# A change to a kernel

A Trainium2 kernel in Tile for eight cores. Each change is traced through the code before it is run; then its result is given, and at the end why.

## The inputs

From the reference program:

~~~python
D_MODEL = 1024
BATCH = 1
SEQ = 1024
DEPTH = 2
CHUNK = 64
EPS = 1e-6
HEAD_DV = 64
RWKV_WIDTH = D_MODEL // 2
RWKV_HEADS = RWKV_WIDTH // HEAD_DV
RWKV_N = HEAD_DV
RWKV_DECAY_LORA = 64
RWKV_AAA_LORA = 64
RWKV_MV_LORA = 32
RWKV_GATE_LORA = 128
RWKV_GN_EPS = 64e-5
GLA_WIDTH = D_MODEL // 4
GLA_HEADS = GLA_WIDTH // HEAD_DV
GLA_DK = HEAD_DV // 2
GLA_GATE_LORA = 16
GLA_GATE_TAU = 16.0
RET_WIDTH = D_MODEL - RWKV_WIDTH - GLA_WIDTH
RET_HEADS = RET_WIDTH // HEAD_DV
RET_DK = HEAD_DV // 2
ROPE_BASE = 10000.0
MIX_WIDTH = RWKV_WIDTH + GLA_WIDTH + RET_WIDTH
IN_SIZES = (RWKV_WIDTH, RWKV_WIDTH, RWKV_WIDTH,
            GLA_HEADS * GLA_DK, GLA_HEADS * GLA_DK, GLA_WIDTH, GLA_WIDTH,
            RET_HEADS * RET_DK, RET_HEADS * RET_DK, RET_WIDTH, RET_WIDTH)
D_IN = sum(IN_SIZES)
D_FF = -(-8 * D_MODEL // (3 * 256)) * 256
kernel_name = 'hymba_rwkv7_gla_retnet_adaln_trunk'
~~~

The reference program's inputs, by name, type and shape, before any split over the cores:

~~~text
x: bfloat16 [1, 1024, 1024]
c: bfloat16 [1, 1024]
ada_w: bfloat16 [2, 1024, 6144]
ada_b: bfloat16 [2, 6144]
norm1_g: bfloat16 [2, 1024]
norm2_g: bfloat16 [2, 1024]
w_in: bfloat16 [2, 1024, 3072]
w_out: bfloat16 [2, 1024, 1024]
rk_mu_rkv: bfloat16 [2, 3, 512]
rk_mu_x: bfloat16 [2, 3, 1024]
rk_w0: bfloat16 [2, 512]
rk_w1: bfloat16 [2, 1024, 64]
rk_w2: bfloat16 [2, 64, 512]
rk_a0: bfloat16 [2, 512]
rk_a1: bfloat16 [2, 1024, 64]
rk_a2: bfloat16 [2, 64, 512]
rk_g1: bfloat16 [2, 1024, 128]
rk_g2: bfloat16 [2, 128, 512]
rk_k_k: bfloat16 [2, 512]
rk_k_a: bfloat16 [2, 512]
rk_r_k: bfloat16 [2, 8, 64]
rk_ln_g: bfloat16 [2, 512]
rk_ln_b: bfloat16 [2, 512]
rk_mu_v: bfloat16 [1, 1024]
rk_v0: bfloat16 [1, 512]
rk_v1: bfloat16 [1, 1024, 32]
rk_v2: bfloat16 [1, 32, 512]
gla_a1: bfloat16 [2, 1024, 16]
gla_a2: bfloat16 [2, 16, 128]
gla_ab: bfloat16 [2, 128]
gla_ln_g: bfloat16 [2, 64]
ffn_w_gate: bfloat16 [2, 1024, 2816]
ffn_w_up: bfloat16 [2, 1024, 2816]
ffn_w_down: bfloat16 [2, 2816, 1024]
norm_f_g: bfloat16 [1024]
~~~

## The kernel

This version passes the check below. Parts that the changes do not touch are left out, as marked.

~~~python
import ml_dtypes
import numpy as np
import concourse.bass as bass
from concourse import mybir
BF = mybir.dt.bfloat16
F32 = mybir.dt.float32
AF = mybir.ActivationFunctionType
OP = mybir.AluOpType
ALL = [list(range(8))]
D, S, T, L = 1024, 1024, 128, 2
EPS = 1e-6
GN_EPS = 64e-5
# ... lines 13 to 18 left out
def _consts():
# ... lines 20 to 22 left out
    parts = {}
# ... lines 24 to 66 left out
    rope = np.stack([cos, sin], axis=0).astype(np.float32)
    sel = np.zeros((8, 128, 16), np.float32)
# ... lines 69 to 73 left out
class InOrder:
    def __init__(self, tc, eng, dep):
        self.tc, self.eng, self.dep, self.on, self.last = tc, eng, dep, False, None
    def __getattr__(self, name):
# ... lines 78 to 80 left out
        def call(*a, **k):
            i = f(*a, **k)
            if hasattr(i, "ins"):
                if self.on and self.last is not None:
                    self.tc.add_manual_dep(i.ins, self.last.ins.name, self.dep, reason="program order")
# ... lines 86 to 88 left out
def kernel(tc, ins, outs):
    nc = tc.nc
    NOSYNC = mybir.DependencyInfo(mybir.DependencyClass.NoSync, mybir.DependencyReason.DATA)
    V, A, P, G = InOrder(tc, nc.vector, NOSYNC), InOrder(tc, nc.scalar, NOSYNC), InOrder(tc, nc.tensor, NOSYNC), nc.gpsimd
# ... lines 93 to 101 left out
    with es:
        cpool = es.enter_context(tc.tile_pool(name="const", bufs=1))
        wring = es.enter_context(tc.tile_pool(name="wring", bufs=11))
        lpool = es.enter_context(tc.tile_pool(name="lora", bufs=1))
        apool = es.enter_context(tc.tile_pool(name="act", bufs=1))
        wk = es.enter_context(tc.tile_pool(name="wk", bufs=2))
        pp = es.enter_context(tc.tile_pool(name="ps", bufs=7, space=bass.MemoryType.PSUM))
        pk = es.enter_context(tc.tile_pool(name="pk", bufs=1, space=bass.MemoryType.PSUM))
        def psum(dt=F32):
# ... lines 111 to 117 stand in the diff
        def work(shape, dt, name, bufs=None):
            tag = share.get(name, name)
            b = 2 if tag in ("ob0", "ob1", "sht") else bufs
            return wk.tile(shape, dt, name=name, tag=tag, bufs=b)
        def bc(ap, n):
            return ap.unsqueeze(2).to_broadcast([ap.shape[0], ap.shape[1], n])
        def bm(ap, n):
            return ap.unsqueeze(1).to_broadcast([ap.shape[0], n, ap.shape[1]])
        def v4(ap):
            return ap.rearrange("p (m t) -> p m t", t=128)
# ... lines 128 to 136 left out
        def act_phase(name, after=()):
            ld = A.preload_act_table_set(name)
            for u in after:
                tc.add_manual_dep(ld.ins, u.ins.name, NOSYNC, reason="table order")
            for u in phase["users"]:
                tc.add_manual_dep(ld.ins, u.ins.name, NOSYNC, reason="table order")
            phase.update(set=name, load=ld, users=[])
        def act(out, in_, func, **kw):
            assert SETS[func] == phase["set"]
            i = A.activation(out, in_, func, **kw)
            tc.add_manual_dep(i.ins, phase["load"].ins.name, NOSYNC, reason="table order")
            phase["users"].append(i)
            return i
        NLE, SIL = "natural_log_exp_and_others", "silu_and_others"
        dmas = []
        depth = [4]
        def wload(out, in_):
            ins_ = nc.sync.dma_start(out=out, in_=in_)
            if len(dmas) >= depth[0]:
                tc.add_manual_dep(
                    ins_.ins, dmas[-depth[0]].ins.name,
                    mybir.DependencyInfo(mybir.DependencyClass.Sync, mybir.DependencyReason.DATA),
                    reason="bound the loads in flight",
# ... lines 160 to 164 left out
        def cc(k, a=0, n=None):
            o, w = coff[k]
            return cb[:, o + a:o + a + (n or w)]
        ident = cc("ident")
        rows = [cpool.tile([128, 128], BF, name="rows%d" % i) for i in range(2)]
# ... lines 170 to 174 left out
        rope = cpool.tile([128, 2, 128], F32, name="rope")
        sel = cpool.tile([128, 16], F32, name="sel")
        PR = {}
# ... lines 178 to 214 left out
                t = wring.tile([128, 4, 768], BF, name="wr", tag="wr")
# ... lines 216 to 220 left out
            t = wring.tile([128, 8, n], BF, name="wr", tag="wr")
# ... lines 222 to 228 left out
        def load_lora(l):
            after = dmas[-1] if dmas else None
            def lload(out, in_):
# ... lines 232 to 234 left out
                tc.add_manual_dep(i.ins, after.ins.name, NOSYNC, reason="behind the loads that are needed first")
            c1 = lpool.tile([128, 8, 304], BF, name="lc1")
# ... lines 237 to 269 left out
        mod = [cpool.tile([128, 48], F32, name="mod%d" % l) for l in range(L)]
        modm = [cpool.tile([128, 6], F32, name="modm%d" % l) for l in range(L)]
        def gather(dst, src, pat):
            with tc.collective(replica_groups=ALL, shared_outs=[dst], sems=1) as c:
                inc = c.remote_dma_broadcast_einops(dst, src, remote_sem=c.sems[0], repeat=pat)
                c.wait_inc(c.sems[0], inc, acquire=[dst])
        def ada_mm(l, tiles, js=range(6), ps=None):
# ... lines 277 to 300 left out
        xh = cpool.tile([128, 8], F32, name="xh")
        ps = psum(BF)
# ... lines 303 to 307 left out
        ps = psum()
# ... lines 309 to 319 left out
        def rms():
# ... lines 321 to 324 left out
            rs = work([128, 129], F32, "rs", 1)
# ... lines 326 to 342 left out
        def halo_stat(rs):
            sq = sqt[0]
            V.tensor_mul(sq[:, :, 0], xh[:], xh[:])
            ps = psum()
            for k in range(8):
                P.matmul(ps[:, 0:1], cc("mean"), sq[:, k, 0:1], start=(k == 0), stop=(k == 7))
            act(rs[:, 0:1], ps[:, 0:1], AF.Ln, bias=epsc[:, 0:1])
            act(rs[:, 0:1], rs[:, 0:1], AF.Exp, scale=-0.5)
        def halo_h(h, rs, s, sh):
            t = work([128, 8], F32, "hh", 1)
            V.scalar_tensor_tensor(t[:], xh[:], rs[:, 0:1], s[:], OP.mult, OP.mult)
            V.tensor_add(t[:], t[:], sh)
            V.tensor_scalar(h[:, :, 0], t[:], sel[:, 8:9], None, OP.mult)
# ... lines 356 to 359 left out
        for l in range(L):
            if l == 0:
                act_phase(NLE)
            rs = rms()
# ... lines 364 to 366 left out
            s1 = scales(l, "n1", 1)
            h = norm_to_h(rs, s1, mod[l][:, 0:8])
            dg = work([128, 4, 64], F32, "dg", 1)
            c1, wa2, g2, vg2 = lw
            dh = work([128, 8, 128], BF, "dh", 1)
            def wcol(c, k, n=128):
                t = win[c // 512]
                return t[:, k, c % 512:c % 512 + n]
            def proj(ps, c):
                for k in range(8):
                    P.matmul(ps, wcol(c, k), h[:, k, 1:129], start=(k == 0), stop=(k == 7))
            def kproj(hf):
                ps = psum()
                for m2 in range(2):
                    for k in range(8):
                        P.matmul(ps[:, m2 * 129 + 1:m2 * 129 + 129], wcol(512 + (hf * 2 + m2) * 128, k), h[:, k, 1:129], start=(k == 0), stop=(k == 7), skip_group_check=True)
                return ps
            def shift_mu(i, name):
                mu = prow(l, "mur", 4, 4 * i)
# ... lines 386 to 469 stand in the diff
            gg = apool.tile([128, 4, 128], BF, name="gg", tag="gg")
            sil = apool.tile([128, 4, 128], BF, name="sil", tag="sil")
            ge = apool.tile([128, 3], F32, name="ge", tag="ge")
# ... lines 473 to 479 stand in the diff
                na = work([128, 128], F32, "na", 1)
                A.activation(z[:], psz[:, 0:128], AF.Identity, bias=prow(l, "ab"))
# ... lines 482 to 492 stand in the diff
                V.tensor_sub(gsc[:, 2:3], bcum[:, 127:128], bcum[:, 63:64])
                V.tensor_scalar(gsc[:, 3:4], bcum[:, 63:64], 1.0 / 16, None, OP.mult)
                ng = work([128, 1], F32, "ng", 1)
                V.tensor_scalar(ng[:], bcum[:, 63:64], -1.0 / 16, None, OP.mult)
                ep = work([128, 128], F32, "gep", 1)
                em = work([128, 128], F32, "gem", 1)
                act(ep[:], bcum[:], AF.Exp, scale=1.0 / 16, bias=ng[:])
                act(em[:], bcum[:], AF.Exp, scale=-1.0 / 16, bias=gsc[:, 3:4])
                act(ge[:], gsc[:, 0:3], AF.Exp, scale=1.0 / 16)
                st["ep"], st["em"] = ep, em
            def gla_qk():
# ... lines 504 to 509 stand in the diff
                ep, em = st["ep"], st["em"]
                V.scalar_tensor_tensor(gq[:, 0, :], psq[:, 0:128], sc, ep[:], OP.mult, OP.mult)
                V.scalar_tensor_tensor(gq[:, 1, :], psq[:, 0:128], sc, em[:], OP.mult, OP.mult)
                V.tensor_mul(gk[:, 0, :], psq[:, 128:256], em[:])
                V.tensor_mul(gk[:, 1, :], psq[:, 128:256], ep[:])
                for u in range(2):
                    G.tensor_mul(gq4[u][:], bm(gq[:, u, :], 4), bc(cc("hm"), 128))
                st["gk"] = gk
            def val(gi):
                c = (1792, 2560)[gi]
# ... lines 520 to 527 stand in the diff
                proj(psq[:, 0:128], 2304)
                proj(psq[:, 128:256], 2432)
# ... lines 530 to 537 stand in the diff
                t1 = st["t1"]
                t2 = work([128, 2, 128], F32, "rt2", 1)
                V.tensor_mul(t2[:], psw2[:, 0:256].rearrange("p (a t) -> p a t", a=2), bm(rope[:, 1, :], 2))
                rot = work([128, 2, 128], BF, "rot", 1)
                kd = work([128, 128], BF, "kd", 1)
                q4 = work([128, 4, 128], BF, "q4r", 1)
                G.tensor_add(rot[:], t1[:], t2[:])
                G.tensor_mul(kd[:], rot[:, 1, :], cf[:, 640:768])
                G.tensor_mul(q4[:], bm(rot[:, 0, :], 4), bc(cc("hm"), 128))
                G.tensor_mul(qi[:], q4[:], bm(cf[:, 512:640], 4))
                st["rot"], st["kd"], st["q4"] = rot, kd, q4
            def gla_kv():
# ... lines 550 to 560 left out
            def ret_kv():
# ... lines 562 to 571 left out
            def gla_att():
                att = []
                for u, mk in ((0, "gml"), (1, "gmu")):
                    psa_ = psum()
                    P.matmul(psa_[:], st["gk"][:, u, :], gq4[u][:].rearrange("p h t -> p (h t)"), start=True, stop=True)
                    t = work([128, 4, 128], BF, "attg%d" % u, 1)
                    V.tensor_mul(t[:], v4(psa_[:]), bm(cc(mk), 4))
                    att.append(t)
                st["att"] = att
            def ret_att():
                psr = psum()
                P.matmul(psr[:], st["rot"][:, 1, :], st["q4"][:].rearrange("p h t -> p (h t)"), start=True, stop=True)
                attr = work([128, 512], BF, "attr", 1)
                V.tensor_mul(attr[:], psr[:], cf[:, 0:512])
                st["attr"] = attr
# ... lines 587 to 600 left out
            def gates(gi):
                if gi == 0:
                    st["gps"] = psum()
                proj(st["gps"][:, gi * 128:gi * 128 + 128], (2048, 2176, 2816, 2944)[gi])
            def gate_e():
                e = work([128, 512], F32, "sge", 1)
                act(e[:], st["gps"][:], AF.Exp, scale=-1.0)
                st["gcp"] = work([128, 512], BF, "gcp", 1)
                A.copy(st["gcp"][:], st["gps"][:])
                return e
            def gate_sil(e):
# ... lines 612 to 617 stand in the diff
            kkr = work([128, 4, 128], F32, "kkr", 1)
            kkp = prow(l, "rk_k_k", 4)
            kks = work([128, 512], BF, "kks", 1)
            for m in range(4):
# ... lines 622 to 629 stand in the diff
            lc = work([128, 4, 129], F32, "lc", 1)
# ... lines 631 to 639 stand in the diff
            epr = work([128, 4, 129], F32, "epr", 1)
            emr = work([128, 4, 128], F32, "emr", 1)
            elt = apool.tile([128, 4], F32, name="elt", tag="elt")
            act(rn[:], rn[:], AF.Ln, scale=float(2.0 ** 30))
            act(rn[:], rn[:], AF.Exp, scale=-0.5, bias=epsc[:, 2:3])
# ... lines 645 to 650 stand in the diff
            kf = work([128, 4, 128], F32, "kf", 1)
            G.tensor_scalar(ta[:], ta[:], 0.5, 0.5, OP.mult, OP.add)
            for m in range(4):
                G.tensor_scalar(kf[:, m, :], ta[:, m, :], kap[:, m:m + 1], hk[:, m:m + 1], OP.mult, OP.add)
            G.tensor_mul(kf[:], kx[:], kf[:])
            ar = apool.tile([128, 4, 2, 128], BF, name="ar", tag="ar")
            bet = work([128, 4, 128], BF, "bet", 1)
            kap_t = work([128, 4, 128], BF, "kapt", 1)
            V.tensor_mul(kkr[:], kkr[:], rn[:].rearrange("p (m t) -> p m t", t=128))
            V.tensor_mul(ta[:], ta[:], emr[:])
# ... lines 661 to 667 stand in the diff
            aup = [aup_[:, g] for g in range(2)]
            for g in range(2):
                sl = slice(64 * g, 64 * g + 64)
                ps = psum()
                for m in range(4):
                    P.matmul(ps[:, m * 128:(m + 1) * 128], ar[sl, m, 0, :], bet[sl, m, :], start=True, stop=True, tile_position=(64 * g, 0))
                V.tensor_mul(aab[g][:], v4(ps[:]), bm(cc("m2"), 4))
            vtok = apool.tile([128, 8, 64], BF, name="vtok", tag="vtok")
# ... lines 676 to 696 stand in the diff
                for m in range(4):
                    P.transpose(pst[:, m * 128:(m + 1) * 128], ar[:, m, 0, :] if kind == "a" else src[:, m, :], ident)
                pv_ = pst[:, 0:512].rearrange("p (h f) -> p h f", f=64)
                if kind == "a":
                    A.activation(rhs[:, :, 0:64], pv_, AF.Copy, scale=-1.0)
                else:
                    A.copy({"v": vtok, "b": btok, "k": ktok}[kind][:], pv_)
            def akv():
                psv = psum()
                for hh in range(8):
                    P.matmul(psv[:, hh * 64:(hh + 1) * 64], aup[hh % 2][:, 2, hh // 2, :], vtok[:, hh, :], start=True, stop=True)
# ... lines 708 to 713 stand in the diff
                P.matmul(psb[:], cc("bsum"), bon[:].rearrange("p m t -> p (m t)"), start=True, stop=True)
                st["psb"] = psb
            def bonus_v():
                psb = st["psb"]
# ... lines 718 to 729 stand in the diff
                    f()
            tt, gt = [None, None], [None, None]
            o1s = []
            for g in range(2):
                o1 = work([128, 4, 128], BF, "ob%d" % g, 2)
                V.tensor_mul(o1[:], aab[g][:], bm(cc("o1"), 4))
                ps = psum()
                P.matmul(v4(ps[:]), ident, bm(ident, 4), start=True, stop=True, skip_group_check=True)
                for q in range(4):
                    P.matmul(ps[:, q * 128:(q + 1) * 128], o1[:, q, :], ident, start=False, stop=True, skip_group_check=True)
                gt[g] = work([128, 4, 128], BF, "gt%d" % g, 1)
                A.copy(gt[g][:], v4(ps[:]))
                o1s.append(o1)
# ... lines 743 to 772 stand in the diff
            else:
                t = work([128, 4, 128], F32, "vd", 1)
                G.tensor_sub(t[:], vfirst[:], vv[:])
                G.tensor_mul(t[:], t[:], sv[:])
# ... lines 777 to 783 stand in the diff
            for li, b in enumerate((2, 4, 8, 16, 32)):
                mask = par(bm(cc("o%d" % b), 4), b, 1)
                for g in range(2):
# ... lines 787 to 789 left out
                    V.tensor_mul(par(pz[g][li][:], b, 1), ps[:, 0:256].rearrange("p (q c u) -> p q c u", q=4, u=b), mask)
                run(plans[li][0])
                for g in range(2):
                    pz_ = pz[g][li]
# ... lines 794 to 813 left out
            wu = apool.tile([128, 8, 128], BF, name="wu", tag="wu")
            wuv = wu[:].rearrange("p (q g) t -> p g q t", g=2)
            for g in range(2):
# ... lines 817 to 819 left out
                (A.copy if g else V.tensor_copy)(wuv[:, g], v4(ps[:]))
# ... lines 821 to 823 left out
            wo = [load_cols(ins["w_out"][l], c * 512, 512) for c in range(2)]
            gall = [work([128, 8, 64], F32, "gall%d" % u, 1) for u in range(2)]
            P.on = V.on = True
            def prefix(a, b):
# ... lines 828 to 833 stand in the diff
            P.matmul(psN[:, 0:256], cc("zero"), cb[:, 0:256], start=True, stop=True, skip_group_check=True)
            for hh in range(8):
                p0, m = 64 * (hh % 2), hh // 2
                P.matmul(psM[p0:p0 + 64, m * 64:m * 64 + 64], wu[:, hh, 0:64], btok[:, hh, :], start=True, stop=True, tile_position=(0, p0))
                P.matmul(psN[p0:p0 + 64, m * 64:m * 64 + 64], ktok[:, hh, :], vtok[:, hh, :], start=False, stop=False, tile_position=(0, p0), skip_group_check=True)
                P.matmul(psN[p0:p0 + 64, m * 64:m * 64 + 64], btok[:, hh, :], wu[:, hh, 64:128], start=False, stop=True, tile_position=(0, p0), skip_group_check=True)
            A.copy(ex[:, 256:512], psN[:, 0:256])
            for m in range(4):
# ... lines 842 to 847 stand in the diff
            for u in range(2):
# ... lines 849 to 866 stand in the diff
            bg = work([128, 4, 128], F32, "bg", 1)
            def carry(j):
                ps = psum()
                for hh in range(8):
                    p0, m = 64 * (hh % 2), hh // 2
                    P.matmul(ps[p0:p0 + 64, m * 64:m * 64 + 64], exa[p0:p0 + 64, j, m * 64:m * 64 + 64],
# ... lines 873 to 888 stand in the diff
            A.activation(osq[:, 0:256], pso[:, 0:256], AF.Square)
            sili = gate_sil(ge_)
            psQ = psum()
            P.matmul(psQ[:].rearrange("p (m t) -> p m t", t=128), ident, ar[:, :, 1, :], start=True, stop=True, skip_group_check=True)
            for hh in range(8):
                p0, m, g = 64 * (hh % 2), hh // 2, hh % 2
# ... lines 895 to 920 stand in the diff
            act(rst[:], psg[:], AF.Ln, bias=epsc[:, 0:1])
            act(rst[:], rst[:], AF.Exp, scale=-0.5)
            carry(6)
            for i in (
                sili,
                G.tensor_mul(lg[:], gg[:], bc(prow(l, "rk_ln_g", 4), 128)),
                G.tensor_add(bg[:], st["bf"][:], bc(prow(l, "rk_ln_b", 4), 128)),
                G.tensor_mul(bg[:], bg[:], gg[:]),
            ):
                tc.add_manual_dep(i.ins, first.ins.name, NOSYNC, reason="behind the wait for the states")
# ... lines 931 to 933 left out
            for hh in range(8):
                p0, m = 64 * (hh % 2), hh // 2
# ... lines 936 to 967 left out
            rs = rms()
# ... lines 969 to 979 left out
            for j2 in range(11):
                t = wring.tile([128, 2, 8, 256], BF, name="wr", tag="wr")
                depth[0] = 2 if j2 < 5 else 4
                ld = wload(t[:, 0], wg[:, :, j2 * 256:(j2 + 1) * 256])
                if j2 == 5:
                    tc.add_manual_dep(ld.ins, exi.ins.name, mybir.DependencyInfo(mybir.DependencyClass.Sync, mybir.DependencyReason.DATA),
                                      reason="the exchange of the states goes first")
# ... lines 987 to 1004 left out
                t = wring.tile([128, 4, 1024], BF, name="wr", tag="wr")
# ... lines 1006 to 1014 left out
            if l == 0:
# ... lines 1016 to 1018 left out
                xla = work([128, 8, 8], F32, "xla", 1)
                gather(xla[:], xl[:], "R p f -> S p R f")
                win = load_win(1, (1, 0, 2, 3, 4, 5))
        rs = rms()
        nf = prow(1, "nf", 8)
        ob = work([128, 8, 128], BF, "obf", 1)
        ot = work([128, 1024], BF, "ot", 1)
        oall = []
        for hf in range(2):
# ... lines 1028 to 1032 left out
            oall.append(wring.tile([128, 8, 512], BF, name="oall%d" % hf, tag="wr"))
        with tc.collective(replica_groups=ALL, shared_outs=[oall[0][:], oall[1][:]], sems=2) as c:
            incs = [c.remote_dma_broadcast_einops(oall[hf][:], ot[:, hf * 512:(hf + 1) * 512], remote_sem=c.sems[hf], repeat="R p f -> S p R f") for hf in range(2)]
            for hf in range(2):
                c.wait_inc(c.sems[hf], incs[hf], acquire=[oall[hf][:]])
        for hf in range(2):
            nc.sync.dma_start(out=outs[0][0, :, hf * 512:(hf + 1) * 512].rearrange("(r p) f -> p r f", p=128), in_=oall[hf][:])
~~~

## The check

Each version is built for the chip and then run in the instruction-level simulator with its race detector on. The run must end, and the outputs must be finite and agree with the reference within bounds. A version can fail by a data race, a semaphore race, a deadlock, NaN or inf, wrong values, a read of memory that it has not written, or a refusal by the build. The simulator fills memory that was never written with NaN and refuses most reads of bytes that still belong to an earlier tile. Tile gives a tile its slot at its first write; tiles of one tag take their slots in the order in which the code first writes them, while other ready work may be reordered; a deadlock over slots is found when the kernel is built.

## Change 1, to the kernel above

~~~diff
--- before.py
+++ after.py
@@ -111,7 +111,7 @@
             return pp.tile([128, 512 if dt == F32 else 1024], dt, name="ps", tag="ps")
         share = {
             "xt": "s1", "yr": "s1", "lc": "s1", "vd": "s2", "rn": "s2", "xrow": "s3", "kf": "s4", "lg": "tw", "bg": "ta", "tg": "gep", "orb": "qkb", "s0": "rot", "gall0": "kx", "gall1": "ta", "gs": "kd", "rst": "s4",
-            "dh": "s3", "kks": "s3", "ot": "s3", "obf": "rr",
+            "dh": "s3", "kks": "kapt", "ot": "s3", "obf": "rr",
             "bon": "s5", "yb": "s5", "attr": "s1", "ysq": "s6", "attg0": "s6", "osq": "s7", "attg1": "s7", "sg": "sht",
             "rt1": "sht", "rt2": "sht", "pl0": "ob0", "pl1": "ob1", "y0": "kkr", "emr": "tw", "sge": "epr", "sve": "s3", "gcp": "gcpt",
         }
@@ -386,84 +386,26 @@
                 om = work([128, 4], F32, name + "om", 1)
                 V.tensor_scalar(om[:], mu, -1.0, 1.0, OP.mult, OP.add)
                 return mu, om
-            def shifted(i, name):
-                mu, om = shift_mu(i, name)
-                out = work([128, 4, 128], F32, name, 1)
+            def sh_mm(i):
+                out = []
                 for hf in range(2):
                     ps = psum()
                     for m2 in range(2):
-                        m = hf * 2 + m2
                         for k in range(8):
-                            P.matmul(ps[:, m2 * 129:m2 * 129 + 129], wcol(i * 512 + m * 128, k), h[:, k, :], start=(k == 0), stop=(k == 7))
-                    for m2 in range(2):
-                        m = hf * 2 + m2
-                        A.activation(out[:, m, :], ps[:, m2 * 129 + 1:m2 * 129 + 129], AF.Copy, scale=om[:, m:m + 1])
-                        V.scalar_tensor_tensor(out[:, m, :], ps[:, m2 * 129:m2 * 129 + 128], mu[:, m:m + 1], out[:, m, :], OP.mult, OP.add)
+                            P.matmul(ps[:, m2 * 129:m2 * 129 + 129], wcol(i * 512 + (hf * 2 + m2) * 128, k), h[:, k, :], start=(k == 0), stop=(k == 7))
+                    out.append(ps)
+                return out
+            def sh_mix(name, pss, mu, om):
+                out = work([128, 4, 128], F32, name, 1)
+                for m in range(4):
+                    ps, c = pss[m // 2], (m % 2) * 129
+                    A.activation(out[:, m, :], ps[:, c + 1:c + 129], AF.Copy, scale=om[:, m:m + 1])
+                    V.scalar_tensor_tensor(out[:, m, :], ps[:, c:c + 128], mu[:, m:m + 1], out[:, m, :], OP.mult, OP.add)
                 return out
             def lora1s(ps, a, n, first):
                 sl = slice(0, 1) if first else slice(1, 128)
                 for k in range(8):
                     P.matmul(ps[:, sl], lcm[:, k, a:a + n], dh[:, k, sl], start=False, stop=(k == 7), skip_group_check=True)
-            l1 = work([128, 128], BF, "l1", 1)
-            l2 = work([128, 128], BF, "l2", 1)
-            l3 = work([128, 128], BF, "l3", 1)
-            ps1, ps2, ps3 = psum(), psum(), psum()
-            parts = [(ps1[:, 0:128], 0, 128), (ps2[:, 0:128], 128, 128), (ps3[0:48, 0:128], 256, 48) if l == 1 else (ps3[32:48, 0:128], 288, 16)]
-            for k in range(8):
-                for ps, a, n in parts:
-                    P.matmul(ps, c1[:, k, a:a + n], h[:, k, 1:129], start=(k == 0), stop=(k == 7), skip_group_check=True)
-            mu, om = shift_mu(1, "kx")
-            if l == 1:
-                xm = work([128, 8, 8], F32, "xm", 1)
-                xmi = V.tensor_mul(xm[:], xla[:], bc(sel[:, 0:8], 8))
-                V.tensor_reduce(xh[:], xm[:].rearrange("p r f -> p f r"), mybir.AxisListType.X, OP.add)
-                halo_stat(rs)
-            else:
-                halo_h(h, rs, s1, mod[l][:, 0:8])
-            act_phase(SIL)
-            V.tensor_sub(dh[:, :, 1:128], h[:, :, 1:128], h[:, :, 2:129])
-            if l == 1:
-                halo_h(h, rs, s1, mod[l][:, 0:8])
-            V.tensor_sub(dh[:, :, 0:1], h[:, :, 0:1], h[:, :, 1:2])
-            def lora2_bias(bias, a=0):
-                ps = psum()
-                ri, o, _ = PR[bias]
-                for m in range(4):
-                    P.matmul(ps[:, m * 128:(m + 1) * 128], rows[ri][:], ident[:, o + a + m:o + a + m + 1].to_broadcast([128, 128]), start=m == 0, stop=False, skip_group_check=True)
-                return ps
-            def lora2(w, p0, p1, src, ps=None):
-                first = ps is None
-                if first:
-                    ps = psum()
-                for m in range(4):
-                    P.matmul(ps[:, m * 128:(m + 1) * 128], w[p0:p1, m * 128:(m + 1) * 128], src[p0:p1, :], start=first, stop=True, skip_group_check=not first)
-                return ps
-            psw = lora2_bias("rk_w0", 4 * l)
-            psa = lora2_bias("rk_a0", 4 * l)
-            lora1s(ps1[:, 0:128], 0, 128, False)
-            kps = [kproj(0), kproj(1)]
-            kx = work([128, 4, 128], F32, "kx", 1)
-            for m in range(4):
-                A.activation(kx[:, m, :], kps[m // 2][:, (m % 2) * 129 + 1:(m % 2) * 129 + 129], AF.Copy, scale=om[:, m:m + 1])
-            lora1s(ps1[:, 0:128], 0, 128, True)
-            act(l1[0:64, :], ps1[0:64, 0:128], AF.Tanh)
-            A.copy(l1[64:128, :], ps1[64:128, 0:128])
-            for m in range(4):
-                ps = kps[m // 2]
-                for k in range(8):
-                    P.matmul(ps[:, (m % 2) * 129:(m % 2) * 129 + 1], wcol(512 + m * 128, k), h[:, k, 0:1], start=(k == 0), stop=(k == 7), skip_group_check=True)
-            pz_ = apool.tile([128, 2, 5, 4, 128], BF, name="pz", tag="exa")
-            for g in range(2):
-                for i in range(5):
-                    mi = G.memset(pz_[:, g, i], 0.0)
-                    if l == 1:
-                        tc.add_manual_dep(mi.ins, xmi.ins.name, mybir.DependencyInfo(mybir.DependencyClass.Sync, mybir.DependencyReason.DATA),
-                                          reason="the halo exchange comes first")
-            pz = [[pz_[:, g, i] for i in range(5)] for g in range(2)]
-            def sigt(ps, name):
-                t = work([128, 4, 128], F32, name, 1)
-                act(t[:], v4(ps[:]), AF.Tanh, scale=0.5)
-                return t
             ex = apool.tile([128, 512], BF, name="ex", tag="ex")
             ex2 = apool.tile([128, 130], BF, name="ex2", tag="ex2")
             exb = apool.tile([128, 8, 130], BF, name="exb", tag="exb")
@@ -473,7 +415,7 @@
             qi = apool.tile([128, 4, 128], BF, name="qi", tag="qi")
             gq4 = [apool.tile([128, 4, 128], BF, name="gq4%d" % u, tag="gq4%d" % u) for u in range(2)]
             st = {}
-            def gla_z():
+            def gla_z1():
                 psz = psum()
                 P.matmul(psz[:, 0:128], vg2[32:48, 0:128], l3[32:48, :], start=True, stop=True, tile_position=(32, 0))
                 z = work([128, 128], F32, "z", 1)
@@ -482,11 +424,12 @@
                 V.scalar_tensor_tensor(na[:], z[:], -1.0, z[:], OP.mult, OP.min)
                 act(na[:], na[:], AF.Exp)
                 act(na[:], na[:], AF.Ln, bias=1.0)
-                V.scalar_tensor_tensor(z[:], z[:], 0.0, na[:], OP.min, OP.subtract)
-                st["z"] = z
-            def gla_exp():
+                st["z"], st["na"] = z, na
+            def gla_z2():
+                z = st["z"]
+                V.scalar_tensor_tensor(z[:], z[:], 0.0, st["na"][:], OP.min, OP.subtract)
                 bcum = work([128, 128], F32, "bcum", 1)
-                V.tensor_tensor_scan(bcum[:], cc("scan", 0, 128), st["z"][:], 0.0, OP.mult, OP.add)
+                V.tensor_tensor_scan(bcum[:], cc("scan", 0, 128), z[:], 0.0, OP.mult, OP.add)
                 gsc = work([128, 4], F32, "gsc", 1)
                 V.tensor_copy(gsc[:, 0:1], bcum[:, 63:64])
                 V.tensor_copy(gsc[:, 1:2], bcum[:, 127:128])
@@ -504,6 +447,9 @@
                 psq = psum()
                 proj(psq[:, 0:128], 1536)
                 proj(psq[:, 128:256], 1664)
+                st["gpsq"] = psq
+            def gla_qk2():
+                psq = st["gpsq"]
                 gq = work([128, 2, 128], BF, "gq", 1)
                 gk = work([128, 2, 128], BF, "gk", 1)
                 sc = 32.0 ** -0.5
@@ -520,8 +466,10 @@
                 ps = psum()
                 for k in range(8):
                     P.matmul(ps[:, 0:256], h[:, k, 1:129], wcol(c, k, 256), start=(k == 0), stop=(k == 7))
+                st["vps%d" % gi] = ps
+            def val2(gi):
                 t = apool.tile([128, 256], BF, name="vt%d" % gi, tag="vt%d" % gi)
-                A.copy(t[:], ps[:, 0:256])
+                A.copy(t[:], st["vps%d" % gi][:, 0:256])
                 st["vt%d" % gi] = t
             def ret_qk():
                 psq = psum()
@@ -530,8 +478,10 @@
                 qk = work([128, 256], BF, "qkb", 1)
                 A.copy(qk[:], psq[:, 0:256])
                 t1 = work([128, 2, 128], F32, "rt1", 1)
-                V.tensor_mul(t1[:], psq[:, 0:256].rearrange("p (a t) -> p a t", a=2), bm(rope[:, 0, :], 2))
+                st["rpsq"] = psq
                 st["qk"], st["t1"] = qk, t1
+            def ret_qk2():
+                V.tensor_mul(st["t1"][:], st["rpsq"][:, 0:256].rearrange("p (a t) -> p a t", a=2), bm(rope[:, 0, :], 2))
             def ret_rope():
                 psw2 = psum()
                 P.matmul(psw2[:, 0:256], cc("swap"), st["qk"][:], start=True, stop=True)
@@ -612,6 +562,75 @@
                 act(e[:], e[:], AF.Ln, bias=1.0)
                 act(e[:], e[:], AF.Exp, scale=-1.0)
                 return G.tensor_mul(sil[:].rearrange("p m t -> p (m t)"), e[:], st["gcp"][:])
+            def lora2_bias(bias, a=0):
+                ps = psum()
+                ri, o, _ = PR[bias]
+                for m in range(4):
+                    P.matmul(ps[:, m * 128:(m + 1) * 128], rows[ri][:], ident[:, o + a + m:o + a + m + 1].to_broadcast([128, 128]), start=m == 0, stop=False, skip_group_check=True)
+                return ps
+            def lora2(w, p0, p1, src, ps=None):
+                first = ps is None
+                if first:
+                    ps = psum()
+                for m in range(4):
+                    P.matmul(ps[:, m * 128:(m + 1) * 128], w[p0:p1, m * 128:(m + 1) * 128], src[p0:p1, :], start=first, stop=True, skip_group_check=not first)
+                return ps
+            def sig(out, ps, n, name):
+                e = work([128, n], F32, name, 1)
+                act(e[:], ps, AF.Exp, scale=-1.0)
+                V.tensor_scalar(e[:], e[:], float(2.0 ** 60), None, OP.min)
+                act(e[:], e[:], AF.Ln, bias=1.0)
+                act(out, e[:], AF.Exp, scale=-1.0)
+            l1 = work([128, 128], BF, "l1", 1)
+            l2 = work([128, 128], BF, "l2", 1)
+            l3 = work([128, 128], BF, "l3", 1)
+            ps1, ps2, ps3 = psum(), psum(), psum()
+            parts = [(ps1[:, 0:128], 0, 128), (ps2[:, 0:128], 128, 128), (ps3[0:48, 0:128], 256, 48) if l == 1 else (ps3[32:48, 0:128], 288, 16)]
+            for k in range(8):
+                for ps, a, n in parts:
+                    P.matmul(ps, c1[:, k, a:a + n], h[:, k, 1:129], start=(k == 0), stop=(k == 7), skip_group_check=True)
+            mu, om = shift_mu(1, "kx")
+            A.copy(l3[32:48, :], ps3[32:48, 0:128])
+            gla_z1()
+            if l == 1:
+                xm = work([128, 8, 8], F32, "xm", 1)
+                xmi = V.tensor_mul(xm[:], xla[:], bc(sel[:, 0:8], 8))
+                V.tensor_reduce(xh[:], xm[:].rearrange("p r f -> p f r"), mybir.AxisListType.X, OP.add)
+                halo_stat(rs)
+            else:
+                halo_h(h, rs, s1, mod[l][:, 0:8])
+            V.tensor_sub(dh[:, :, 1:128], h[:, :, 1:128], h[:, :, 2:129])
+            if l == 1:
+                halo_h(h, rs, s1, mod[l][:, 0:8])
+            V.tensor_sub(dh[:, :, 0:1], h[:, :, 0:1], h[:, :, 1:2])
+            gla_z2()
+            act_phase(SIL)
+            psw = lora2_bias("rk_w0", 4 * l)
+            psa = lora2_bias("rk_a0", 4 * l)
+            lora1s(ps1[:, 0:128], 0, 128, False)
+            kps = [kproj(0), kproj(1)]
+            kx = work([128, 4, 128], F32, "kx", 1)
+            for m in range(4):
+                A.activation(kx[:, m, :], kps[m // 2][:, (m % 2) * 129 + 1:(m % 2) * 129 + 129], AF.Copy, scale=om[:, m:m + 1])
+            lora1s(ps1[:, 0:128], 0, 128, True)
+            act(l1[0:64, :], ps1[0:64, 0:128], AF.Tanh)
+            A.copy(l1[64:128, :], ps1[64:128, 0:128])
+            for m in range(4):
+                ps = kps[m // 2]
+                for k in range(8):
+                    P.matmul(ps[:, (m % 2) * 129:(m % 2) * 129 + 1], wcol(512 + m * 128, k), h[:, k, 0:1], start=(k == 0), stop=(k == 7), skip_group_check=True)
+            pz_ = apool.tile([128, 2, 5, 4, 128], BF, name="pz", tag="exa")
+            for g in range(2):
+                for i in range(5):
+                    mi = G.memset(pz_[:, g, i], 0.0)
+                    if l == 1:
+                        tc.add_manual_dep(mi.ins, xmi.ins.name, mybir.DependencyInfo(mybir.DependencyClass.Sync, mybir.DependencyReason.DATA),
+                                          reason="the halo exchange comes first")
+            pz = [[pz_[:, g, i] for i in range(5)] for g in range(2)]
+            def sigt(ps, name):
+                t = work([128, 4, 128], F32, name, 1)
+                act(t[:], v4(ps[:]), AF.Tanh, scale=0.5)
+                return t
             lora2(wa2, 0, 64, l1, psw)
             tw = sigt(psw, "tw")
             lora2(wa2, 64, 128, l1, psa)
@@ -622,8 +641,10 @@
                 V.scalar_tensor_tensor(kx[:, m, :], kps[m // 2][:, (m % 2) * 129:(m % 2) * 129 + 128], mu[:, m:m + 1], kx[:, m, :], OP.mult, OP.add)
             for m in range(4):
                 V.tensor_scalar(kkr[:, m, :], kx[:, m, :], kkp[:, m:m + 1], None, OP.mult)
+            gla_qk()
             A.activation(kks[:], kkr[:].rearrange("p m t -> p (m t)"), AF.Square)
             ta = sigt(psa, "ta")
+            ret_qk()
             act_phase(NLE)
             psn = psum()
             P.matmul(psn[:], cc("bsum"), kks[:], start=True, stop=True)
@@ -631,9 +652,14 @@
             G.memset(lc[:, :, 0], 0.0)
             lb = work([128, 4], F32, "lb", 1)
             rn = work([128, 512], F32, "rn", 1)
+            for gi in range(2):
+                val(gi)
+            rmu, rom = shift_mu(0, "rr")
+            rps = sh_mm(0)
             for m in range(4):
                 V.tensor_tensor_scan(lc[:, m, 1:129], cc("scan", 0, 128), tw[:, m, :], 0.0, OP.add, OP.add)
                 if m == 1:
+                    gla_qk2()
                     V.tensor_scalar(rn[:], psn[:], 1e-24, None, OP.max)
             V.tensor_copy(lb[:], lc[:, :, 128])
             V.tensor_sub(lc[:], lc[:], bc(lb[:], 129))
@@ -645,6 +671,8 @@
             act(emr[:], lc[:, :, 1:129], AF.Exp, scale=0.5 * C0)
             act(epr[:], lc[:], AF.Exp, scale=-0.5 * C0)
             act(elt[:], lb[:], AF.Exp, scale=-0.5 * C0)
+            val2(0)
+            val2(1)
             kap = prow(l, "rk_k_a", 4)
             hk = work([128, 4], F32, "hk", 1)
             G.tensor_scalar(hk[:], kap, -1.0, 1.0, OP.mult, OP.add)
@@ -661,7 +689,6 @@
             V.tensor_mul(bet[:], kkr[:], ta[:])
             V.tensor_mul(ar[:, :, 0, :], kkr[:], epr[:, :, 0:128])
             G.tensor_mul(kap_t[:], kf[:], emr[:])
-            P.on = A.on = False
             aab_ = apool.tile([128, 2, 4, 128], BF, name="aab", tag="aab")
             aup_ = apool.tile([128, 2, 3, 4, 128], BF, name="aup", tag="aup")
             aab = [aab_[:, g] for g in range(2)]
@@ -676,21 +703,19 @@
             btok = apool.tile([128, 8, 64], BF, name="btok", tag="btok")
             ktok = apool.tile([128, 8, 64], BF, name="ktok", tag="ktok")
             rhs = apool.tile([128, 8, 128], BF, name="rhs", tag="rhs")
-            def pair(u, g, mask=True):
+            def pmask(u, g):
+                V.tensor_mul(aup[g][:, u], v4(st["pair%d%d" % (u, g)][:]), bm(cc("up"), 4))
+            def pair(u, g):
                 sl = slice(64 * g, 64 * g + 64)
                 ps = psum()
                 for m in range(4):
                     P.matmul(ps[:, m * 128:(m + 1) * 128], (bet if u == 0 else kap_t)[sl, m, :],
                              ar[sl, m, 0 if u == 2 else 1, :], start=True, stop=True, tile_position=(64 * g, 0))
-                if not mask:
-                    st["pair%d" % g] = ps
-                    return
-                dst = aup[g][:, u]
                 if u == 2:
-                    A.copy(dst, v4(ps[:]))
-                    G.tensor_mul(dst, dst, bm(cc("nu"), 4))
+                    A.copy(aup[g][:, u], v4(ps[:]))
+                    G.tensor_mul(aup[g][:, u], aup[g][:, u], bm(cc("nu"), 4))
                 else:
-                    V.tensor_mul(dst, v4(ps[:]), bm(cc("up"), 4))
+                    st["pair%d%d" % (u, g)] = ps
             def tok(kind):
                 src = {"v": vb, "b": bet, "k": kap_t, "a": None}[kind]
                 pst = psum(BF)
@@ -708,6 +733,7 @@
                 A.copy(rhs[:, :, 64:128], psv[:].rearrange("p (h f) -> p h f", f=64))
             def bonus():
                 bon = work([128, 4, 128], BF, "bon", 1)
+                rr = st["rr"]
                 G.tensor_mul(rr[:], rr[:], bc(prow(l, "rk_r_k", 4), 128))
                 G.tensor_mul(bon[:], rr[:], kf[:])
                 psb = psum()
@@ -718,12 +744,16 @@
                 bf = work([128, 4, 128], F32, "vd", 1)
                 V.tensor_mul(bf[:], v4(psb[:]), vv[:])
                 st["bf"] = bf
+            def mixr():
+                st["rr"] = sh_mix("rr", rps, rmu, rom)
+            def ar1():
+                V.tensor_mul(ar[:, :, 1, :], st["rr"][:], epr[:, :, 1:129])
             plans = [
-                ((lambda: val(1),), (lambda: pair(2, 0),)),
-                ((ret_qk,), (lambda: pair(2, 1), lambda: tok("a"))),
-                ((ret_rope,), (lambda: tok("b"), lambda: tok("k"))),
-                ((gla_kv, gla_att), (lambda: tok("v"),)),
-                ((ret_kv, ret_att), (akv,)),
+                ((ret_qk2, mixr), (lambda: pair(2, 0), lambda: pair(2, 1))),
+                ((ret_rope,), (ar1, lambda: tok("a"))),
+                ((lambda: tok("b"),), (gla_kv,)),
+                ((lambda: tok("k"),), (ret_kv,)),
+                ((lambda: tok("v"),), (akv,)),
             ]
             def run(fs):
                 for f in fs:
@@ -743,30 +773,19 @@
             for g in range(2):
                 tt[g] = work([128, 4, 128], BF, "tt%d" % g, 1)
                 V.tensor_add(tt[g][:], o1s[g][:], bm(ident, 4))
-            V.on = False
-            def sig(out, ps, n, name):
-                e = work([128, n], F32, name, 1)
-                act(e[:], ps, AF.Exp, scale=-1.0)
-                V.tensor_scalar(e[:], e[:], float(2.0 ** 60), None, OP.min)
-                act(e[:], e[:], AF.Ln, bias=1.0)
-                act(out, e[:], AF.Exp, scale=-1.0)
+            vmu, vom = shift_mu(2, "vv")
+            vps = sh_mm(2)
             for f in (False, True):
-                lora1s(ps2[:, 0:128], 128, 128, f)
                 if l == 1:
                     lora1s(ps3[0:32, 0:128], 256, 32, f)
-            A.copy(l3[32:48, :], ps3[32:48, 0:128])
-            sig(l2[:], ps2[:, 0:128], 128, "tg")
+                lora1s(ps2[:, 0:128], 128, 128, f)
             if l == 1:
                 A.copy(l3[0:32, :], ps3[0:32, 0:128])
                 psv = lora2(vg2, 0, 32, l3, lora2_bias("v0"))
                 sv = work([128, 4, 128], F32, "sv", 1)
                 sig(sv[:].rearrange("p m t -> p (m t)"), psv[:], 512, "sve")
-            rr = shifted(0, "rr")
-            gla_z()
-            gla_exp()
-            gla_qk()
-            V.tensor_mul(ar[:, :, 1, :], rr[:], epr[:, :, 1:129])
-            vv = shifted(2, "vv")
+            vv = sh_mix("vv", vps, vmu, vom)
+            sig(l2[:], ps2[:, 0:128], 128, "tg")
             if l == 0:
                 G.tensor_copy(vfirst[:], vv[:])
                 vb = vfirst
@@ -777,7 +796,6 @@
                 vb = work([128, 4, 128], BF, "vb", 1)
                 G.tensor_add(vb[:], vv[:], t[:])
                 G.tensor_add(vv[:], vv[:], t[:])
-            val(0)
             def par(ap, b, odd):
                 v = ap.rearrange("p q (c e u) -> p q c e u", e=2, u=b)
                 return v[:, :, :, odd, :]
@@ -828,6 +846,7 @@
                 for j in range(a, b):
                     for u in range(2):
                         V.scalar_tensor_tensor(gall[u][:, j + 1, :], gall[u][:, j, :], cf[:, 768:769] if u else exf[:, j, :], exb[:, j, 64 * u:64 * u + 64], OP.mult, OP.add)
+            P.on = V.on = A.on = False
             G.tensor_mul(dg[:], bm(cc("id2"), 4), bc(elt[:, 0:4], 64))
             psM = psum()
             psN = psum()
@@ -842,6 +861,11 @@
                 exi = V.scalar_tensor_tensor(ex[:, m * 64:m * 64 + 64], psM[:, m * 64:m * 64 + 64], elt[:, m:m + 1], dg[:, m, :], OP.mult, OP.add)
             exa = apool.tile([128, 8, 512], BF, name="exa", tag="exa")
             gather(exa[:], ex[:], "R p f -> S p R f")
+            for gi in range(4):
+                gates(gi)
+            ge_ = gate_e()
+            gla_att()
+            ret_att()
             gs = work([128, 2, 64], BF, "gs", 1)
             exf = work([128, 8, 1], F32, "exf", 1)
             V.tensor_copy(exf[:], exb[:, :, 128:129])
@@ -849,18 +873,13 @@
                 V.memset(gall[u][:, 0, :], 0.0)
                 V.tensor_copy(gall[u][:, 1, :], exb[:, 0, 64 * u:64 * u + 64])
             prefix(1, 7)
-            for g in range(2):
-                pair(0, g)
             V.tensor_scalar(gs[:, 0:1, :], gall[0][:, bass.ds(pv_id, 1), :], ge[:, 0:1], None, OP.mult)
             V.tensor_copy(gs[:, 1:2, :], gall[1][:, bass.ds(pv_id, 1), :])
-            for g in range(2):
-                pair(1, g, mask=False)
-            for gi in range(4):
-                gates(gi)
-            ge_ = gate_e()
+            V.tensor_scalar(ge_[:], ge_[:], float(2.0 ** 60), None, OP.min)
             o_local()
             rk_gate()
             bonus()
+            pair(0, 0)
             yf = apool.tile([128, 8, 128], BF, name="yf", tag="rhs")
             qt = apool.tile([128, 4, 128], BF, name="qt", tag="qt")
             lg = work([128, 4, 128], F32, "lg", 1)
@@ -873,16 +892,16 @@
                              exa[p0:p0 + 64, j - 1, 256 + m * 64:256 + m * 64 + 64], start=True, stop=True, tile_position=(p0, p0))
                 return V.tensor_add(exa[:, j, 256:512], ps[:, 0:256], exa[:, j, 256:512])
             first = carry(1)
-            V.tensor_scalar(ge_[:], ge_[:], float(2.0 ** 60), None, OP.min)
-            V.tensor_mul(aup[0][:, 1], v4(st["pair0"][:]), bm(cc("up"), 4))
+            pmask(0, 0)
             pso = st["pso"]
             for u, qq in ((0, gq4[0]), (1, qi)):
                 for hh in range(4):
                     po = 64 * (hh % 2)
                     c0 = u * 256 + (hh // 2) * 128
                     P.matmul(pso[po:po + 64, c0:c0 + 128], gs[:, u, :], qq[:, hh, :], start=False, stop=True, tile_position=(0, po), skip_group_check=True)
+            pair(0, 1)
             carry(2)
-            V.tensor_mul(aup[1][:, 1], v4(st["pair1"][:]), bm(cc("up"), 4))
+            pmask(0, 1)
             orb = work([128, 256], BF, "orb", 1)
             A.copy(orb[:], pso[:, 256:512])
             osq = work([128, 512], BF, "osq", 1)
@@ -895,26 +914,28 @@
                 P.matmul(psQ[p0:p0 + 64, m * 128:(m + 1) * 128], wu[:, hh, 0:64], aup[g][:, 0, m, :], start=False, stop=True, tile_position=(0, p0), skip_group_check=True)
             for m in range(4):
                 A.activation(qt[:, m, :], psQ[:, m * 128:(m + 1) * 128], AF.Copy, scale=elt[:, m:m + 1])
+            pair(1, 0)
             carry(3)
-            bonus_v()
+            pmask(1, 0)
             psr = psum()
             P.matmul(psr[:, 0:256], cc("cent"), orb[:], start=True, stop=True)
             A.activation(osq[:, 256:512], psr[:, 0:256], AF.Square)
             psY = psum()
             P.matmul(psY[:], cc("zero"), cb[:, 0:512], start=True, stop=True, skip_group_check=True)
-            for hh in range(4):
+            for hh in range(8):
+                p0, m, g = 64 * (hh % 2), hh // 2, hh % 2
+                P.matmul(psY[p0:p0 + 64, m * 128:(m + 1) * 128], wu[:, hh, 64:128], aup[g][:, 0, m, :], start=False, stop=True, tile_position=(0, p0), skip_group_check=True)
+            pair(1, 1)
+            carry(4)
+            pmask(1, 1)
+            V.memset(exa[:, 7, 256:512], 0.0)
+            carry(5)
+            bonus_v()
+            for hh in range(8):
                 p0, m, g = 64 * (hh % 2), hh // 2, hh % 2
                 P.matmul(psY[p0:p0 + 64, m * 128:(m + 1) * 128], vtok[:, hh, :], aup[g][:, 1, m, :], start=False, stop=False, tile_position=(0, p0), skip_group_check=True)
-                P.matmul(psY[p0:p0 + 64, m * 128:(m + 1) * 128], wu[:, hh, 64:128], aup[g][:, 0, m, :], start=False, stop=True, tile_position=(0, p0), skip_group_check=True)
-            carry(4)
-            V.memset(exa[:, 7, 256:512], 0.0)
-            for hh in range(4, 8):
-                p0, m, g = 64 * (hh % 2), hh // 2, hh % 2
-                P.matmul(psY[p0:p0 + 64, m * 128:(m + 1) * 128], vtok[:, hh, :], aup[g][:, 1, m, :], start=False, stop=False, tile_position=(0, p0), skip_group_check=True)
-                P.matmul(psY[p0:p0 + 64, m * 128:(m + 1) * 128], wu[:, hh, 64:128], aup[g][:, 0, m, :], start=False, stop=True, tile_position=(0, p0), skip_group_check=True)
             y0 = work([128, 512], F32, "y0", 1)
             A.copy(y0[:], psY[:])
-            carry(5)
             psg = psum()
             P.matmul(psg[:], cc("bmean"), osq[:], start=True, stop=True)
             rst = work([128, 512], F32, "rst", 1)
~~~

### Trace

1. Hunks in order.
 - `share["kks"]`: tag s3 to tag kapt.
 - `shifted` splits into `sh_mm` (two PSUM tiles) and `sh_mix`. The l1/l2/l3 block moves below the definitions.
 - `gla_z`/`gla_exp` become `gla_z1`/`gla_z2`. `gla_qk`, `val` and `ret_qk` each hold their PSUM tile in `st` until a second half.
 - The moved block calls `gla_z1` before the halo and `gla_z2` before `act_phase(SIL)`.
 - `gla_qk`, `ret_qk`, `val` and `sh_mm(0)` are issued around `psn`; `gla_qk2` sits inside the scan loop, `val2` after `elt`.
 - `P.on = A.on = False` and `V.on = False` go; one `P.on = V.on = A.on = False` comes after `prefix`.
 - `pair` keeps its PSUM tile for u 0 and 1, and `pmask` masks later. `plans` is reordered.
 - `gates`, `gla_att` and `ret_att` follow the exa gather. The pairs go before and between the carries, and `psY` takes the `wu` products before the `vtok` products.

2. Tag kapt. Is a `kks` byte still read when `kap_t` is first written? `kks` is read only by `P.matmul(psn[:], cc("bsum"), kks[:]...)`. `rn` comes from `psn`, `kkr` from `rn`, and `kap_t` is written later in the code. Both tiles are 1024 bytes per partition. The previous layer's `kap_t` is last read in `tok("k")` and `pair(1, g)`, before this layer's `kks`. The move also matters for s3: `dh` is now read by `lora1s(ps2...)` under in-order TensorE, past where `kks` is written. On one shared slot that would have been a cycle; on kapt it is none. `sve`, still on s3, is first written after both `lora1s` calls of the `for f` loop, so `dh` is already finished with.

3. PSUM slots up to `psn`, layer 1, seven slots of tag ps. `ps1, ps2, ps3` make 3. `psz` and the halo's `ps` come and go. `psw`, `psa` bring 5, `kps` brings 7. `l1` releases `ps1`, `tw` releases `psw`: 5. `gla_qk` brings 6. `ta` releases `psa` and the `kx` updates release `kps`; after `ret_qk` the live set is ps2, ps3, gpsq, rpsq, 4. `psn` brings 5, `val(0)` and `val(1)` bring 7.

4. `sh_mm(0)` then wants two more. Does TensorE, held in code order, wait on something behind itself? The releases are `gla_qk2` and `V.tensor_scalar(rn[:], psn[:], 1e-24...)`, both VectorE at m == 1. VectorE before them needs `tw`, `rom`, and for `gla_qk2` the `ep`/`em` from `gla_z2`. None needs a matmul behind `sh_mm(0)`. The first `rps` gets gpsq's slot and the second psn's. No cycle here; layer 0 has one slot more because `ps3` is freed after `l3[32:48]`.

5. Onward, layer 1: ps2, ps3, rpsq, vps0, vps1, rps0, rps1 = 7. `val2` frees two on ScalarE, whose earlier work needs `lc`, `lb` and `rn`. The `aab` products and the `gt` products each use passing tiles: 5 + 2 at most. `sh_mm(2)` then makes exactly 7. Next `lora2_bias("v0")` needs one: `A.copy(l3[0:32, :], ps3[0:32, 0:128])` frees `ps3`, and its `lora1s` inputs precede it in TensorE order. `sh_mix("vv")` frees two and `sig(l2...)` frees ps2, leaving rpsq, rps0, rps1. Level 0 of the inversion adds two, masked before `run(plans[0][0])`, which frees the three. The middle levels hold nothing beyond their own tiles in the printed lines; lines 794 to 813 are left out.

6. Are moved reads fed? `ret_rope` (plan 1) reads `st["t1"]`, written in `ret_qk2` (plan 0). `ar1` (plan 1) reads `rr` from `mixr` (plan 0) and `epr`. `tok("k")` precedes `tok("v")`, which precedes `akv`; `akv` needs `vtok` and `aup[:, 2]`, the latter from plan 0. `gla_kv` and `ret_kv` take `gk`, `kd` and the `vt` tiles, set earlier. `o_local` follows `gla_att` and `ret_att`. `bonus` takes `st["rr"]` after `ar1`; its in-place product is a tracked write after read. Every name resolves before its call.

7. Activation sets. `gla_z1` and `gla_z2` use Exp and Ln before `act_phase(SIL)`, so in NLE; Tanh for `l1`, `tw`, `ta` lies between SIL and the second NLE. The asserts hold on the printed order, with `rms` and `halo_stat` already using NLE functions there.

8. Other shared tags: `gep` is read by `gla_qk2` before `tg`; `emr` on tw is written after the four scans; `sge` on epr after `ar1`; `gall1` on ta after `bet`, and `bg` after `gs`; `attg1` on s7 is read by `o_local` before `osq`; `rst` on s4 comes after `bonus` reads `kf`. All in code order.

9. Tail with ordering off. `gates` puts four accumulation groups into one bank. Could another group's start clear bits mid-group? The Trainium skill's PSUM page says a `first_mm` clears the whole bank's bits on its quadrants. The four chains write one bank of one tile, and there Tile keeps TensorE's matmuls in queue order as the code has them, across the groups as well as along each k. Nothing printed makes a later group overtake.

10. Tail slots. `psb` stays until `bonus_v`, with `pso`, `psQ`, then `psr` and `psY`, plus one pair and one carry: below 7 even if `pso` is in this pool. Every release depends on earlier code only.

11. `psY`: the zero product starts the whole 512 columns, then `wu` with `start=False, stop=True`, then `vtok` with `start=False, stop=False`. Does ending on `stop=False` spoil the read in `A.copy(y0[:], psY[:])`? The PSUM page says `last_mm` has no observable effect and a synchronised read of a partial sum is allowed; `skip_group_check=True` covers the group check. `pmask(0, g)` and `pmask(1, g)` write each `aup` plane before its product. The sum is the same terms in another order.

12. Weighing: the slot wait of `sh_mm(0)` at 7 live tiles is the riskiest access, and `gla_qk2()` with the `rn` maximum at m == 1 closes it. The remaining doubt is the left-out inversion lines. No fault stands on the printed code; the forecast is a pass.

Verdict before the run: it passes the check (chance of passing: 75 in 100).

### Result

The version passed the check.

## Why change 1 passed

A near version deadlocked:

~~~text
concourse.bass_interp.DeadlockException: Deadlock detected!
Tile hk_2812 (needed by I-2813, InstTensorScalarPtr from kernel.py::678) is waiting for a slot of tag 'hk' (without tag= or offset=, a tile's tag is its name) of pool 'wk' (bufs=1); all of that tag's slots are held by hk_749.
Tile gall0_1200 (needed by I-1292, InstMemset from kernel.py::82) is waiting for a slot of tag 'kx' of pool 'wk' (bufs=1); all of that tag's slots are held by kx_543.
Tile kks_612 (needed by I-638, InstActivation from kernel.py::82) is waiting for a slot of tag 's3' of pool 'wk' (bufs=1); all of that tag's slots are held by dh_418.
[cut]
~~~

From that version to this one:

~~~diff
--- before.py
+++ after.py
@@ -112,5 +112,5 @@
         share = {
             "xt": "s1", "yr": "s1", "lc": "s1", "vd": "s2", "rn": "s2", "xrow": "s3", "kf": "s4", "lg": "tw", "bg": "ta", "tg": "gep", "orb": "qkb", "s0": "rot", "gall0": "kx", "gall1": "ta", "gs": "kd", "rst": "s4",
-            "dh": "s3", "kks": "s3", "ot": "s3", "obf": "rr",
+            "dh": "s3", "kks": "kapt", "ot": "s3", "obf": "rr",
             "bon": "s5", "yb": "s5", "attr": "s1", "ysq": "s6", "attg0": "s6", "osq": "s7", "attg1": "s7", "sg": "sht",
             "rt1": "sht", "rt2": "sht", "pl0": "ob0", "pl1": "ob1", "y0": "kkr", "emr": "tw", "sge": "epr", "sve": "s3", "gcp": "gcpt",
@@ -779,4 +779,5 @@
                 if l == 1:
                     lora1s(ps3[0:32, 0:128], 256, 32, f)
+                lora1s(ps2[:, 0:128], 128, 128, f)
             if l == 1:
                 A.copy(l3[0:32, :], ps3[0:32, 0:128])
@@ -785,6 +786,4 @@
                 sig(sv[:].rearrange("p m t -> p (m t)"), psv[:], 512, "sve")
             vv = sh_mix("vv", vps, vmu, vom)
-            for f in (False, True):
-                lora1s(ps2[:, 0:128], 128, 128, f)
             sig(l2[:], ps2[:, 0:128], 128, "tg")
             if l == 0:
~~~

The easiest place to break was tag s3. `dh` is still needed by `lora1s(ps2[:, 0:128], 128, 128, f)`, a late matmul, while `A.activation(kks[:], ...)` comes much earlier. The new line puts `kks` on `kapt`, whose slot is wanted by `kap_t` only after `psn` has read `kks`. The second hunk moves the `ps2` calls ahead of the first write of `sve`, also on s3; they still stand behind `psn`, so that move alone would not open the cycle below.

The near version kept `"kks": "s3"`. The message says `kks_612`, needed by an InstActivation, waits for s3 (bufs=1), held by `dh_418`. That slot is freed only after the late `lora1s` matmuls. TensorE is kept in program order there (`P.on`), so they stand behind `P.matmul(psn[:], cc("bsum"), kks[:], ...)`, which needs `kks`: a closed cycle. The `hk` and `gall0` waits are likely consequences, since `hk_749` and `kx_543` are released only after `kf`, and `kf` reads `ta`, whose Tanh follows the blocked `kks` activation on ScalarE.

The rule comes from the slot statement under "The check" and from the message: a tile gets its slot at first write, and a one-slot tag waits for its holder's last reader. Such a deadlock is found at build, before any output could be compared.

The other tight place, seven PSUM slots at `sh_mm(0)`, is opened by `gla_qk2()` and the `rn` maximum at `m == 1`, neither of which needs a later matmul.

On a chip. No chip run of this version is shown, and a pass in the simulator leaves that open.

The trace in hindsight. The forecast was right. Step 2 decided it: it named the cycle of `dh` and `kks` on one slot, exactly what the near run shows, and the tag change that removes it. Steps 3 to 5 recount correctly, reaching seven live tiles at `val(1)` and again at `sh_mm(2)`.



Step 5's inversion levels, step 6's placing of the second plan lists, and steps 8 and 10 on `o_local` rested partly on left-out lines. The result agrees with step 9 on the order of the `gates` groups.

To carry over. When a change moves a tile's last reader later on an engine kept in program order, check every tile first written after it on its one-slot tag: if its first write feeds an instruction ahead of that reader on the same engine, the slot wait closes a cycle.
